# A change to a kernel

A Trainium2 kernel in raw Bass. Each change is traced through the code before it is run; then its result is given, and at the end why.

## The inputs

From the reference program:

~~~python
D_MODEL = 1024
BATCH = 1
SEQ = 512
DEPTH = 1
HEAD_DIM = 64
POOL_WIDTH = D_MODEL // 4
POOL_WINDOWS = (2, 4, 8, 16)
POOL_GROUPS = len(POOL_WINDOWS)
POOL_GROUP_DIM = POOL_WIDTH // POOL_GROUPS
ATTN_WIDTH = D_MODEL - POOL_WIDTH
ATTN_HEADS = ATTN_WIDTH // HEAD_DIM
DILATION_CFG = ((128, 1), (512, 4), (2048, 16))
N_DIL = len(DILATION_CFG)
HEADS_PER_DIL = ATTN_HEADS // N_DIL
ATTN_OUT_WIDTH = HEADS_PER_DIL * HEAD_DIM
IN_PROJ_WIDTH = POOL_WIDTH + 3 * ATTN_WIDTH
OUT_PROJ_WIDTH = POOL_WIDTH + ATTN_OUT_WIDTH
ROT_DIM = HEAD_DIM // 4
ROPE_THETA = 500000.0
D_FF = 11 * D_MODEL // 4
CONV_WIDTH = 3
BLOCK = 128
NORM_EPS = 1e-6
N_MOD = 6
MEM_LEN = 256
CONV_W = 512
ATT_HEADS = 8
ATT_DH = 64
ATT_W = ATT_HEADS * ATT_DH
MOBA_BLOCK = 256
MOBA_TOPK = 3
Q_CHUNK = 16
MEM_HEADS = 4
MEM_DH = 128
MEM_W = MEM_HEADS * MEM_DH
NUM_BUCKETS = 32
MAX_EXACT = NUM_BUCKETS // 2
MAX_DISTANCE = 1024
D_FF_2 = 2816
FFN_CONV_WIDTH = 3
N_BRANCHES = 3
RMS_EPS = 1e-6
NEG = -1e30
def setup_inputs(seed=0):
    out = dict(first_inputs(seed))
    for name, value in second_inputs(seed + 1).items():
        if name != "x":
            out[name + "_2"] = value
    return out
def setup_inputs(seed=0):
    import zlib
    import numpy as np
    out = dict(_drawn_inputs(seed))
    spreads = {}
    factors = {'b_pool': 3.358,
     'conv_b': 5.073,
     'g_mem_2': 8.0,
     'b_gate_2': 8.0,
     'ffn_conv_b_2': 7.692,
     'rel_bias_2': 8.0}
    for name, (base, spread) in spreads.items():
        noise = np.random.default_rng([zlib.crc32(name.encode()), seed]).standard_normal(out[name].shape)
        drawn = base * np.exp(spread * noise) if base else spread * noise
        out[name] = __import__('jax').numpy.asarray(drawn.astype(out[name].dtype))
    for name, factor in factors.items():
        out[name] = (out[name] * factor).astype(out[name].dtype)
    return out
~~~

## The kernel

This version passes the check below. Parts that the changes do not touch are left out, as marked.

~~~python
from contextlib import ExitStack
import concourse.bass as bass
from concourse import mybir
F32 = mybir.dt.float32
F32R = mybir.dt.float32r
I32 = mybir.dt.int32
ACT = mybir.ActivationFunctionType
ALU = mybir.AluOpType
X = mybir.AxisListType.X
P = 128
D = 1024
S = 512
KD = D // P
TT = S // P
UC = 256
D_FF = 2816
KF = D_FF // P
FF_PAIRS = D_FF // UC
EPS = 1e-6
NEG = -1e30
DH = 64
GROUPS = 3
GH = 4
POOL_PAD = 16
WINDOWS = (2, 4, 8, 16)
HEADS2 = 8
MEM = 256
MEM_HEADS = 4
TWO_PI = 6.283185307179586
MAGIC = 12582912.0
BUCKETS = 32
REL = S + P
C_ID = 0
C_PREV, C_CAUSAL, C_BLOCK = 0, 128, 256
C_FREQ, C_SEL, C_RC, C_RW, C_END = 384, 392, 648, 680, 810
VEC = {
# ... lines 37 to 43 left out
}
D_IN, D_OUT, D_UP1, D_DOWN1 = 0, 10, 14, 36
D_IN2, D_BR0, D_KV, D_BR1, D_BR2 = 52, 64, 72, 78, 86
D_OUT2, D_UP2, D_DOWN2, D_END = 94, 98, 120, 136
ADA_W, ADA_K = 512, 4
ADA_ORDER = (2, 0, 3, 1, 4, 5, 6, 7, 8, 9, 10, 11)
ADA_FIRST, ADA_REST = 4, 8
SPREAD_BY = ((0, 1), (2, 1), (0, 2), (1, 1), (0, 3), (2, 2), (0, 4), (1, 2))
DOWN_K = (6, 6, 5, 5)
DOWN_K0 = (0, 6, 12, 17)
def bank_use(d):
    if d <= D_UP1:
        return d // 2
    if d < D_IN2:
        return D_UP1 // 2 + (d - D_DOWN1) // 8
    if d <= D_UP2:
        return D_UP1 // 2 + 2 + (d - D_IN2) // 2
    return D_UP1 // 2 + 2 + (D_UP2 - D_IN2) // 2 + (d - D_DOWN2) // 8
def by_token(d):
    return D_IN < d < D_OUT or D_IN2 + 10 <= d < D_BR0 or d in (D_KV + 2, D_KV + 3)
def reads_whole(d):
    return by_token(d) or d in (D_IN, D_IN2, D_KV)
def pair_of(d):
    if D_DOWN1 <= d < D_IN2:
        return (d - D_DOWN1) // 4 % 2
    if d >= D_DOWN2:
        return (d - D_DOWN2) // 4 % 2
    return d % 2
TILES1 = [(g, b, 2 if g == 0 and b > 0 else 1) for g in range(GROUPS) for b in range(TT)]
# ... lines 73 to 76 left out
SPLITS = {N_PRE1: 0, N_PREF1: 1, N_PRE2: 2, N_MEM: 3, N_PREF2: 4}
RESID = {N_POST1: 0, N_POSTF1: 1, N_POST2: 2, N_POSTF2: 3}
def build(nc, a, out):
    ctx = ExitStack()
    with ctx:
        def sb(name, shape, dt=F32):
            return ctx.enter_context(nc.sbuf_tensor(name, shape, dt))
        def sem(name):
            return ctx.enter_context(nc.semaphore(name))
# ... lines 86 to 93 left out
        ctx.enter_context(nc.sbuf_tensor("front", [P, 3 * KD * S + 16], F32))
# ... lines 95 to 98 left out
        hL = nc.alloc_sbuf_tensor_at("hL", [P, KD, S], F32R, offset=front + 2 * tile_bytes)
        raw = sb("raw", [P, 2, KD, UC])
        WH = sb("WH", [P, 2, KD, UC], F32R)
        WL = sb("WL", [P, 2, KD, UC], F32R)
        base = (nc.sbuf_base + 31) // 32 * 32
        room = nc.sbuf_usable_end - base
        ctx.enter_context(nc.sbuf_tensor("arena", [P, (room - 64) // 4], F32))
        def at(name, shape, kib, dt=F32):
            free = 4
            for n in shape[1:]:
                free *= n
            assert kib * 1024 + free <= room - 64, (name, kib * 1024 + free, room)
            return nc.alloc_sbuf_tensor_at(name, shape, dt, offset=base + int(kib * 1024))
# ... lines 112 to 122 left out
        K = at("K", [P, C_END - P], 99.5)
# ... lines 124 to 171 left out
        ps = ctx.enter_context(nc.psum_tensor("ps", [P, 8, 512], F32))
        scratch = nc.dram_tensor("bias_rows", (HEADS2, P, REL), F32, kind="Internal")
        ident = ident_t[:]
        def v(name, n=0, count=1):
            t, r, _ = VEC[name]
            if isinstance(n, int):
                return vec[:, t, r + n:r + n + count]
            return vec[:, t, bass.ds(n + r, count)]
# ... lines 180 to 189 left out
        hi_done = sem("hi_done")
        lo_done = sem("lo_done")
        pe_seg = sem("pe_seg")
        banks_read = [sem("banks_read0"), sem("banks_read1")]
# ... lines 194 to 270 left out
        def unit(w, n, nk):
            return w[:, n, :].rearrange("p (k n) -> p k n", n=UC), nk
        def unit_source(d):
            if d < D_OUT:
                return unit(a["w_in"], d, KD)
            if d < D_UP1:
                return unit(a["w_out"], d - D_OUT, 4)
            if D_DOWN1 <= d < D_IN2 or d >= D_DOWN2:
                w, r = (a["w_down"], d - D_DOWN1) if d < D_IN2 else (a["w_down_2"], d - D_DOWN2)
                g, q = r // 4, r % 4
                part = w[:, g, UC * DOWN_K0[q]:UC * (DOWN_K0[q] + DOWN_K[q])]
                return part.rearrange("p (k n) -> p k n", n=UC), DOWN_K[q]
            if D_UP1 <= d < D_DOWN1 or D_UP2 <= d < D_DOWN2:
                w, r = (a["w_up"], d - D_UP1) if d < D_IN2 else (a["w_up_2"], d - D_UP2)
                return unit(w, r, KD)
            if d < D_BR0:
                return unit(a["w_in_2"], d - D_IN2, KD)
            if D_KV <= d < D_KV + 4:
                return unit(a["w_mem_kv_2"], d - D_KV, KD)
            if D_KV + 4 <= d < D_BR1:
                return unit(a["w_in_2"], 12 + d - D_KV - 4, KD)
            if d < D_OUT2:
                br, d0, w = next((i, x, y) for i, x, y in (
                    (2, D_BR2, a["w_mem_out_2"]), (1, D_BR1, a["w_attn_out_2"]), (0, D_BR0, a["w_conv_out_2"])) if d >= x)
                j, r = (d - d0) // 2, (d - d0) % 2
                if r == 0:
                    return unit(a["w_in_2"], 14 + 4 * br + j, KD)
                return unit(w, j, 4)
            return unit(a["w_out_2"], d - D_OUT2, KD)
        def split_chunks(d):
            if D_UP1 <= d < D_DOWN1 + 2 or D_UP2 <= d < D_DOWN2 + 2:
                return KD
            return unit_source(d)[1]
        def key_blocks(n):
            return sum(t[2] for t in TILES1[:n])
        def pairs_before(n):
            return sum(1 for t in TILES23[:n] if t[0] == "mem" or t[2] % 2 == 1)
        steps = [("start",)] + [("squares", N_PRE1, k) for k in range(KD)]
        steps += [("ada", 0), ("ada_turn", 0), ("ada", 1), ("ada_turn", 1), ("norm", N_PRE1), ("split", 0)]
# ... lines 310 to 355 left out
        def residual(n, nxt, between=()):
            return [("norm", n), ("resid", n), *between] + [("squares", nxt, k) for k in range(KD)] + [("norm", nxt), ("apply", nxt)]
        steps += with_squares(D_OUT, D_UP1, 1, N_POST1) + residual(N_POST1, N_PREF1) + [("up", 0)]
        steps += with_squares(D_DOWN1, D_IN2, 4, N_POSTF1) + residual(N_POSTF1, N_PRE2)
        for d in range(D_IN2, D_BR0):
            steps += [("seg", d, 0), ("seg", d, 1), ("evac_in2", d), ("split", d + 2)]
            if d == D_IN2 + 6:
                steps += [("bias_load",)]
        def branch(d0):
            out = []
            for d in range(d0, d0 + 8):
                out += [("seg", d, 0), ("seg", d, 1), ("split", d + 2), ("evac_br", d)]
            return out
# ... lines 369 to 389 left out
            tiles += [("lo2", last - 1)]
            out = []
            for i, tile in enumerate(tiles):
                out += [tile]
                for piece in pieces[i * len(pieces) // len(tiles):(i + 1) * len(pieces) // len(tiles)]:
                    out += piece
            return out
        pieces = branch_pieces(D_BR0)
        beside, turned_beside = pieces[-10:-6], pieces[-6:]
        steps += attend(0, len(TILES2), pieces[:-10])
        steps += [("mem_load",)] + sum(beside, []) + sum(turned_beside, [])
        steps += [("squares", N_MEM, k) for k in range(KD)] + [("norm", N_MEM), ("apply", N_MEM)]
        for d in range(D_KV, D_BR1):
            steps += [("seg", d, 0), ("seg", d, 1), ("split", d + 2), ("evac_kv", d)]
        steps += attend(len(TILES2), len(TILES23), branch_pieces(D_BR1))
        for step in branch(D_BR2):
            steps += [step]
            if step[0] == "evac_br" and step[1] % 2 == 1:
                steps += [("merge", step[1] - D_BR2 - 1), ("merge", step[1] - D_BR2)]
        steps += with_squares(D_OUT2, D_UP2, 1, N_POST2) + residual(N_POST2, N_PREF2) + [("up", 1)]
        steps += with_squares(D_DOWN2, D_END, 4, N_POSTF2) + [("norm", N_POSTF2), ("resid", N_POSTF2)]
        def by_residue(t):
            return t.rearrange("p (r i) -> p r i", r=TT)
        def of_residue(t):
            return t.bitcast(F32).rearrange("p (i r) -> p r i", r=TT)
        def wait_x(eng, n, k):
            r = RESID[n]
            if k % 3 == 2:
                eng.wait_ge(x_added[1], 2 * r + k // 3 + 1)
            else:
                eng.wait_ge(x_added[0], 6 * r + k + 1 - (k + 1) // 3)
        def wait_h(eng, n, k):
            eng.wait_ge(h_lo[k % 2], KD // 2 * SPLITS[n] + k // 2 + 1)
        def walk(handlers):
            for step in steps:
                f = handlers.get(step[0])
                if f is not None:
                    f(*step[1:])
        def y_of(d):
            if d < D_UP1:
                return y1, 2 * (d - D_OUT)
            if d < D_IN2:
                return yff, 2 * ((d - D_DOWN1) // 4)
            if d < D_UP2:
                return y2, 2 * (d - D_OUT2)
            return yff, 2 * ((d - D_DOWN2) // 4)
        def banks(d):
            p = pair_of(d)
            return ps[:, 2 * p:2 * p + 2, :]
        norm_source = {
            N_PRE1: (xT, S), N_POST1: (y1, S), N_PREF1: (xT, S), N_POSTF1: (yff, S), N_PRE2: (xT, S),
            N_MEM: (memT, MEM), N_POST2: (y2, S), N_PREF2: (xT, S), N_POSTF2: (yff, S)}
        gains = {
            N_PRE1: colA[:, 0, :], N_POST1: colA[:, 1, :], N_PREF1: colA[:, 2, :], N_POSTF1: colA[:, 3, :],
            N_PRE2: v("g_pre_mix_2", 0, 8), N_MEM: v("g_mem_2", 0, 8), N_POST2: v("g_post_mix_2", 0, 8),
            N_PREF2: v("g_pre_ffn_2", 0, 8), N_POSTF2: v("g_post_ffn_2", 0, 8)}
        shifts = {N_PRE1: mod[:, 0:8], N_PREF1: mod[:, 24:32]}
        y_units = {N_POST1: D_OUT, N_POST2: D_OUT2, N_POSTF1: D_DOWN1, N_POSTF2: D_DOWN2}
        def tile2(n):
            kind, i, h, nb = TILES23[n]
            return (kind, i, h, nb, h // 2, DH * (h % 2)) if kind == "self" else (kind, i, h, nb, h, 0)
        block = ctx.enter_context(nc.Block())
        @block.sync
        def _(sp):
            def load(d):
                src, nk = unit_source(d)
                if d >= 2:
                    sp.wait_ge(lo_done, 2 * (d - 1))
                sp.dma_start(raw[:, d % 2, 0:nk, :], src).then_inc(raw_loaded[d % 2], 16)
            def ada(n):
                if n >= 3:
                    sp.wait_ge(ada_used, n - 2)
                src = a["w_ada"][:, 2 * ADA_ORDER[n // 2] + n % 2, :].rearrange("p (k n) -> p k n", n=ADA_W)
                sp.dma_start(adaw[:, n % 3, :, :], src).then_inc(ada_loaded[n % 3], 16)
            def up(w, d0):
                with sp.Fori(0, FF_PAIRS) as j:
                    for half in range(2):
                        sp.wait_ge(lo_done, j * 4 + 2 * (d0 + half - 1))
                        src = w[:, bass.ds(j * 2 + half, 1), :].rearrange("p o (k n) -> p (o k) n", n=UC)
                        sp.dma_start(raw[:, half, :, :], src).then_inc(raw_loaded[half], 16)
            def dense(d0, d1):
                for d in range(d0, d1):
                    load(d)
            for n in range(2 * ADA_FIRST):
                if n == 4:
                    load(0)
                ada(n)
            load(1)
            for d in range(2, D_OUT):
                ada(2 * ADA_FIRST + 2 * (d - 2))
                ada(2 * ADA_FIRST + 2 * (d - 2) + 1)
                load(d)
            dense(D_OUT, D_UP1)
            up(a["w_up"], D_UP1)
            dense(D_DOWN1, D_UP2)
            up(a["w_up_2"], D_UP2)
            dense(D_DOWN2, D_END)
            for c in range(0, KD, 2):
                wait_x(sp, N_POSTF2, c)
                wait_x(sp, N_POSTF2, c + 1)
                sp.dma_start(out[:, c:c + 2, :], xT[:, c:c + 2, :]).then_inc(out_stored, 16)
            sp.wait_ge(out_stored, 16 * KD // 2)
        @block.gpsimd
        def _(pool):
            def cut(d):
                nk = split_chunks(d)
                for m in range(2):
                    cols = slice(m * P, (m + 1) * P)
                    pool.wait_ge(hi_done, 2 * d + m + 1)
                    pool.tensor_tensor(WL[:, d % 2, 0:nk, cols], raw[:, d % 2, 0:nk, cols],
                                       WH[:, d % 2, 0:nk, cols].bitcast(F32), ALU.subtract).then_inc(lo_done, 1)
            own = [0]
            def link(ins):
                own[0] += 1
                ins.then_inc(pool_own, 1)
                pool.wait_ge(pool_own, own[0])
            def resid(n):
                for k in range(KD):
                    if k % 3 == 2:
                        continue
                    if n == N_POST1 and k == 0:
                        pool.wait_ge(x_back, 16)
                    pool.wait_ge(delta_ready, KD * RESID[n] + k + 1)
                    pool.tensor_tensor(xT[:, k, :], xT[:, k, :], dl[:, k % 4, :], ALU.add).then_inc(x_added[0], 1)
            def apply(n, k0=0, k1=KD):
                w = norm_source[n][1]
                hi, lo = (memH, memL) if n == N_MEM else (hH, hL)
                for k in range(k0 + 1, k1, 2):
                    pool.wait_ge(h_hi, KD * SPLITS[n] + k + 1)
                    pool.tensor_tensor(lo[:, k, :], dl[:, k % 4, 0:w], hi[:, k, :].bitcast(F32), ALU.subtract
                                       ).then_inc(h_lo[1], 1)
            def up(f):
                d0 = (D_UP1, D_UP2)[f]
                with pool.Fori(0, FF_PAIRS) as j:
                    for half in range(2):
                        pool.wait_ge(hi_done, j * 4 + 2 * (d0 + 2 + half + 1))
                        pool.tensor_tensor(WL[:, half, :, :], raw[:, half, :, :],
                                           WH[:, half, :, :].bitcast(F32), ALU.subtract).then_inc(lo_done, 2)
            def spread_lo_tiles():
                pool.wait_ge(pe_seg, 8)
                pool.wait_ge(spread_hi, KD)
                for k in (1, 5):
                    wait_h(pool, N_PRE1, k)
                    pool.tensor_copy(by_residue(hpL[:, k, :]), of_residue(hL[:, k, :])).then_inc(spread_lo[2], 1)
            def windows():
                pool.wait_ge(banks_read[0], 1)
                pool.wait_ge(k_loaded, 32)
                for k in (KD - 2, KD - 1):
                    wait_h(pool, N_PRE1, k)
                end = POOL_PAD + S
                for m in range(2):
                    A, B = win[:, 0, :], win[:, 1, :]
                    link(pool.tensor_tensor(A[:, 1:end], u[:, m, 1:end], u[:, m, 0:end - 1], ALU.add))
                    link(pool.tensor_tensor(B[:, 3:end], A[:, 3:end], A[:, 1:end - 2], ALU.add))
                    if m == 1:
                        link(pool.tensor_tensor(A[:, 7:end], B[:, 7:end], B[:, 3:end - 4], ALU.add))
                        link(pool.tensor_tensor(B[:, 15:end], A[:, 15:end], A[:, 7:end - 8], ALU.add))
                    for half, t in ((0, A), (1, B)):
                        r = slice(64 * half, 64 * half + 64)
                        rc = K[r, C_RC + 16 * m:C_RC + 16 * m + 16]
                        link(pool.tensor_tensor(t[r, 16:32], t[r, 16:32], rc, ALU.mult))
                        pool.tensor_tensor(u[r, m, 16:32], t[r, 16:32], u[r, m, 16:32], ALU.subtract).then_inc(pool_mixed, 1)
                        link(pool.tensor_scalar(t[r, 32:end], t[r, 32:end], K[r, C_RW + m:C_RW + m + 1], None, ALU.mult))
                        pool.tensor_tensor(u[r, m, 32:end], t[r, 32:end], u[r, m, 32:end], ALU.subtract).then_inc(pool_mixed, 1)
                    pool.wait_ge(pool_mixed, 4 * m + 4)
            walk({"split": cut, "spread_lo": spread_lo_tiles, "windows": windows, "resid": resid, "apply": apply, "up": up})
        @block.scalar
        def _(sc):
            own = [0]
            def link(ins):
                own[0] += 1
                ins.then_inc(act_own, 1)
                sc.wait_ge(act_own, own[0])
            def start():
                sc.dma_start(vec[:], a["vec"]).then_inc(vec_loaded, 16)
                sc.dma_start(ident_t[:], a["table"][:, C_ID:C_ID + P]).then_inc(k_loaded, 16)
                sc.dma_start(xT[:], a["x"]).then_inc(x_loaded, 16)
                sc.dma_start(K[:], a["table"][:, P:C_END]).then_inc(k_loaded, 16)
                sc.dma_start(posi[:], a["positions"]).then_inc(pos_loaded, 16)
                sc.dma_start(wpool[:], a["w_pool"].rearrange("(m g) c d -> (g c) m d", g=2)).then_inc(wpool_loaded, 16)
                sc.wait_ge(vec_loaded, 16)
                sc.activation(small[:, 0:8], v("c", 0, 8), ACT.Exp, scale=-1.0).then_inc(silu_exp, 1)
            def trig_tables():
                sc.wait_ge(angle_ready, 2)
                sc.activation(sinT[:].rearrange("p g t f -> p (g t) f"), trig[:, 2, :, :], ACT.Sin).then_inc(trig_ready, 1)
                sc.activation(cosT[:].rearrange("p g t f -> p (g t) f"), trig[:, 3, :, :], ACT.Sin).then_inc(trig_ready, 1)
            def split(d):
                r = d
                nk = split_chunks(d)
                sc.wait_ge(raw_loaded[r % 2], 16 * (r // 2 + 1))
                for m in range(2):
                    cols = slice(m * P, (m + 1) * P)
                    if d >= 2:
                        sc.wait_ge(pe_seg, 2 * (d - 2) + (2 if reads_whole(d - 2) else m + 1))
                    sc.activation(WH[:, d % 2, 0:nk, cols], raw[:, d % 2, 0:nk, cols], ACT.Copy).then_inc(hi_done, 1)
            def squares(n, k):
                src, w = norm_source[n]
                m = KD * n + k
                if n == N_PRE1:
                    sc.wait_ge(x_loaded, 16)
                elif n == N_MEM:
                    sc.wait_ge(mem_loaded, 16)
                elif n in y_units:
                    d = y_units[n] + (k // 2 if n in (N_POST1, N_POST2) else 4 * (k // 2))
                    sc.wait_ge(banks_read[pair_of(d)], bank_use(d) + 1)
# ... lines 595 to 602 left out
            def norm(n):
                c = norm_source[n][1] // P
                sc.wait_ge(var_ready, n + 1)
                sc.activation(nt[:, 0, 4:4 + c], nt[:, 0, 0:c], ACT.Sqrt).then_inc(std_ready, 1)
# ... lines 607 to 616 left out
            def spread_hi_tile(k):
                if k == 0:
                    sc.wait_ge(h_hi, KD)
                sc.activation(by_residue(hpH[:, k, :]), of_residue(hH[:, k, :]), ACT.Copy).then_inc(spread_hi, 1)
            def spread_lo_tiles():
                sc.wait_ge(pe_seg, 8)
                sc.wait_ge(spread_hi, KD)
                for k in (3, 7):
                    wait_h(sc, N_PRE1, k)
                    sc.activation(by_residue(hpL[:, k, :]), of_residue(hL[:, k, :]), ACT.Copy).then_inc(spread_lo[1], 1)
# ... lines 627 to 642 left out
            def turn(e):
                dst = qT if e % 2 == 0 else kT
                for hp in range(2):
                    sc.wait_ge(turned, 2 * e + hp + 1)
                    sc.activation(dst[:, 2 * (e // 2) + hp, :], ps[:, 5 + hp, :], ACT.Copy).then_inc(turn_read, 1)
            def pool_step():
                for m in range(2):
# ... lines 650 to 652 left out
                    for half in range(2):
                        r = slice(64 * half, 64 * half + 64)
                        ins = sc.activation(win[r, m, 0:S], ps[r, 2 * m + half, :], ACT.Identity,
                                            bias=small[r, 16 + m:17 + m], scale=v("pool_scale", m)[r, :])
# ... lines 657 to 666 left out
            def mid(n):
                if n >= 2:
                    sc.wait_ge(pv_done, n - 1)
                for kb in range(TILES1[n][2]):
                    sc.wait_ge(pt_done, key_blocks(n) + kb + 1)
                    sc.activation(PT1[:, n % 2, kb, :], ps[:, 6, :], ACT.Copy).then_inc(pt_read, 1)
            def combine():
                sc.wait_ge(gap_ready, 1)
                sc.activation(alpha[:], alpha[:], ACT.Exp, scale=DH ** -0.5).then_inc(gap_exp, 1)
                for hp in range(2):
                    sc.wait_ge(attn_ready, hp + 1)
                    sc.activation(hH[:, 2 + hp, :], comb[:, 0, :], ACT.Copy).then_inc(cat_hi, 1)
            def evac_y(d):
                sc.wait_ge(pe_seg, 2 * d + 2)
                y, c = y_of(d)
                if d == D_DOWN1 + 3:
                    sc.wait_ge(rrow_stored, 16)
                sc.activation(y[:, c:c + 2, :], banks(d), ACT.Copy).then_inc(banks_read[pair_of(d)], 1)
            def up(f):
                d0 = (D_UP1, D_UP2)[f]
                t0 = 4 * FF_PAIRS if f else 0
                with sc.Fori(0, FF_PAIRS) as j:
                    def cut(half):
                        d = d0 + 2 + half
                        sc.wait_ge(raw_loaded[half], j * 16 + 16 * (d // 2 + 1))
                        sc.wait_ge(pe_seg, j * 4 + 2 * (d - 2) + 2)
                        sc.activation(WH[:, half, :, :], raw[:, half, :, :], ACT.Copy).then_inc(hi_done, 2)
                    def seed(m, half):
                        if f == 0:
                            w2, b = v("conv_w", j * 2 + (44 + m)), v("conv_b", j * 2 + m)
                        else:
                            c = j * 2 + (22 * half + m)
                            w2, b = v("ffn_conv_w_2b", c), v("ffn_conv_b_2", c)
                        sc.activation(act[:, 2 * half + m, :], ps[:, 2 * half + m, :], ACT.Identity,
                                      bias=b, scale=w2).then_inc(seeded, 1)
                    sc.wait_ge(hid_lo, j * 2 + (2 + 2 * FF_PAIRS * f))
                    sc.wait_ge(pe_seg, j * 4 + 2 * d0 + 1)
                    seed(0, 0)
                    sc.wait_ge(pe_seg, j * 4 + 2 * d0 + 2)
                    seed(1, 0)
                    cut(0)
                    for m in range(2):
                        sc.wait_ge(gate_conv, j * 2 + (m + 3 + 2 * FF_PAIRS * f))
                        sc.activation(act[:, m, :], act[:, m, :], ACT.Gelu_apprx_tanh).then_inc(gelu_done, 1)
                    if f == 1:
                        for m in range(2):
                            sc.wait_ge(pe_seg, j * 4 + 2 * d0 + 3 + m)
                            seed(m, 1)
                    cut(1)
                    for m in range(2):
                        sc.wait_ge(hid_ready, j * 2 + (m + 3 + 2 * FF_PAIRS * f))
                        sc.activation(hidH[:, bass.ds(j * 2 + m, 1), :], act[:, m:m + 1, :], ACT.Copy).then_inc(hid_hi, 1)
            def bias_fetch():
                sc.wait_ge(alpha_spread, 2)
                sc.dma_start(hot[:], a["hot"]).then_inc(hot_loaded, 16)
                sc.dma_start(rel[:], a["rel_bias_2"]).then_inc(hot_loaded, 16)
            def bias_rows():
                sc.wait_ge(rrow_ready, 2)
                sc.dma_start(scratch.ap(), rrow[:].unsqueeze(1).broadcast_to([HEADS2, P, REL])).then_inc(rrow_stored, 16)
# ... lines 726 to 790 left out
            def mem_load():
                sc.wait_ge(pv2_done, len(TILES2))
                sc.dma_start(memT[:], a["mem_2"]).then_inc(mem_loaded, 16)
# ... lines 794 to 803 left out
            def merge(c):
                sc.wait_ge(merged_ready, 16 + c + 1)
                sc.activation(mgH[:, c, :], merged[:, c, :], ACT.Copy).then_inc(m_hi, 1)
# ... lines 807 to 813 left out
        def _(ve):
            own = [0]
            def link(ins):
                own[0] += 1
                ins.then_inc(dve_own, 1)
                ve.wait_ge(dve_own, own[0])
# ... lines 820 to 852 left out
            def ada(n):
                if n == 0:
                    ve.wait_ge(cact_ready, 1)
                elif n == ADA_FIRST:
                    ve.wait_ge(scaled, KD)
                total = ps[:, 6 if n < ADA_FIRST else 4, :]
                for k in range(KD):
                    piece = 2 * n + k // ADA_K
                    if k % ADA_K == 0:
                        ve.wait_ge(ada_loaded[piece % 3], 16 * (piece // 3 + 1))
                    w, c = adaw[:, piece % 3, k % ADA_K, :], small[:, 32 + k:33 + k]
                    if k == 0:
                        ins = ve.tensor_scalar(total, w, c, None, ALU.mult)
                    elif k < KD - 1:
                        ins = ve.scalar_tensor_tensor(out=total, in0=w, scalar=c, in1=total, op0=ALU.mult, op1=ALU.add)
                    else:
                        if n >= 2:
                            ve.wait_ge(ada_turned, n - 1)
                        ins = ve.scalar_tensor_tensor(out=acc[:, n % 2, :], in0=w, scalar=c, in1=total, op0=ALU.mult, op1=ALU.add)
                    if k % ADA_K < ADA_K - 1:
                        link(ins)
                    else:
                        ins.then_inc(ada_used, 1)
                        ve.wait_ge(ada_used, piece + 1)
                ve.sem_inc(ada_summed, 1)
            def ada_end(part):
                if part < 2:
# ... lines 880 to 882 left out
                    ve.wait_ge(mod_summed, 2 * part + 2)
                    ks = slice(4 * part, 4 * part + 4)
                    ve.scalar_tensor_tensor(out=colA[:, 0, ks], in0=mod[:, 8 + 4 * part:12 + 4 * part], scalar=1.0,
                                            in1=v("g_pre_mix", 4 * part, 4), op0=ALU.add, op1=ALU.mult).then_inc(mod_ready, 1)
                    ve.wait_ge(mod_ready, part + 1)
# ... lines 888 to 911 left out
            def apply(n, k0=0, k1=KD):
                src, w = norm_source[n]
                hi, lo = (memH, memL) if n == N_MEM else (hH, hL)
                for k in range(k0, k1 + 2):
# ... lines 916 to 921 left out
                    if i >= k0 and i % 2 == 0:
                        ve.wait_ge(h_hi, KD * SPLITS[n] + i + 1)
                        ve.tensor_tensor(lo[:, i, :], dl[:, i % 4, 0:w], hi[:, i, :].bitcast(F32), ALU.subtract
                                         ).then_inc(h_lo[0], 1)
            def resid(n):
# ... lines 927 to 937 left out
            def spread_lo_tiles():
                ve.wait_ge(pe_seg, 8)
                ve.wait_ge(spread_hi, KD)
                for k in (0, 2, 4, 6):
                    wait_h(ve, N_PRE1, k)
                    ve.tensor_copy(by_residue(hpL[:, k, :]), of_residue(hL[:, k, :])).then_inc(spread_lo[0], 1)
            def evac_in(d):
                if d == 0:
                    for k in (KD - 2, KD - 1):
                        wait_h(ve, N_PRE1, k)
                    ve.memset(u[:, :, 0:POOL_PAD], 0.0).then_inc(pads_zero, 1)
            def turn(e):
# ... lines 950 to 961 left out
                link(ins)
                ve.tensor_tensor(t1, rope[:, 0, :, :, :], rope[:, 1, :, :, :], ALU.subtract).then_inc(rope_done, 1)
                ve.tensor_tensor(t2, rope[:, 2, :, :, :], rope[:, 3, :, :, :], ALU.add).then_inc(rope_done, 1)
            def pool_step():
                for m in range(2):
                    ve.wait_ge(cat_hi, m + 1)
                    ve.tensor_tensor(hL[:, m, :], win[:, m, 0:S], hH[:, m, :].bitcast(F32), ALU.subtract).then_inc(cat_lo, 1)
            def front(n):
                g, b, nk = TILES1[n]
# ... lines 971 to 997 left out
            def combine():
# ... lines 999 to 1001 left out
                wide = [GH, GROUPS, S]
                ve.tensor_tensor(alpha[:], stats[:, 0, :, :], amax[:, 0, :].unsqueeze(1).broadcast_to(wide), ALU.subtract
                                 ).then_inc(gap_ready, 1)
                ve.wait_ge(gap_exp, 1)
# ... lines 1006 to 1011 left out
                for hp in range(2):
# ... lines 1013 to 1021 left out
                    ve.wait_ge(cat_hi, 3 + hp)
                    ve.tensor_tensor(hL[:, 2 + hp, :], comb[:, 0, :], hH[:, 2 + hp, :].bitcast(F32), ALU.subtract
                                     ).then_inc(cat_lo, 1)
            def up(f):
                d0 = (D_UP1, D_UP2)[f]
                done = 2 * FF_PAIRS * f
                own0 = own[0]
                per = 2 + 2 * f
                with ve.Fori(0, FF_PAIRS) as j:
                    n = [0]
                    def conv(m, half):
                        t, z = act[:, 2 * half + m, :], ps[:, 2 * half + m, :]
                        if f == 0:
                            w1, w0 = v("conv_w", j * 2 + (22 + m)), v("conv_w", j * 2 + m)
                            ve.wait_ge(seeded, j * 2 + (m + 1))
                        else:
                            w1, w0 = v("ffn_conv_w_2", j * 2 + (44 + 22 * half + m)), v("ffn_conv_w_2", j * 2 + (22 * half + m))
                            ve.wait_ge(seeded, j * 4 + (2 * FF_PAIRS + 2 * half + m + 1))
                        n[0] += 1
                        ve.scalar_tensor_tensor(out=t[:, 1:S], in0=z[:, 0:S - 1], scalar=w1, in1=t[:, 1:S],
                                                op0=ALU.mult, op1=ALU.add).then_inc(dve_own, 1)
                        ve.wait_ge(dve_own, j * per + (own0 + n[0]))
                        return ve.scalar_tensor_tensor(out=t[:, 2:S], in0=z[:, 0:S - 2], scalar=w0, in1=t[:, 2:S],
                                                       op0=ALU.mult, op1=ALU.add)
                    conv(0, 0).then_inc(gate_conv, 1)
                    conv(1, 0).then_inc(gate_conv, 1)
                    if f == 1:
                        conv(0, 1).then_inc(val_conv, 1)
                        conv(1, 1).then_inc(val_conv, 1)
                        ve.wait_ge(val_conv, j * 2 + 4)
                    for m in range(2):
                        ve.wait_ge(gelu_done, j * 2 + (m + 1 + done))
                        if f == 0:
                            ve.wait_ge(pe_seg, j * 4 + 2 * d0 + 3 + m)
                            other = ps[:, 2 + m, :]
                        else:
                            other = act[:, 2 + m, :]
                        ve.tensor_tensor(act[:, m, :], act[:, m, :], other, ALU.mult).then_inc(hid_ready, 1)
                    for m in range(2):
                        ve.wait_ge(hid_hi, j * 2 + (m + 1 + done))
                        ve.tensor_tensor(hidL[:, bass.ds(j * 2 + m, 1), :], act[:, m:m + 1, :],
                                         hidH[:, bass.ds(j * 2 + m, 1), :].bitcast(F32), ALU.subtract).then_inc(hid_lo, 1)
                    assert n[0] == per
                own[0] += per * FF_PAIRS
            def bias_rows():
                ve.wait_ge(rel_done, 1)
                ve.tensor_tensor(rrow[:, 0:S], ps[0:HEADS2, 6, :], hot[0:HEADS2, REL:REL + S], ALU.add).then_inc(rrow_ready, 1)
                ve.tensor_tensor(rrow[:, S:REL], ps[0:HEADS2, 7, 0:P], hot[0:HEADS2, REL + S:2 * REL], ALU.add
                                 ).then_inc(rrow_ready, 1)
            def evac_in2(d):
# ... lines 1072 to 1082 left out
                elif kind == 2:
# ... lines 1084 to 1099 left out
                    for m in range(2):
                        c = 2 * j + m
                        ve.wait_ge(conv_hi, c + 1)
                        ve.tensor_tensor(bufAL[:, c, :], sq[:, m, :], bufAH[:, c, :].bitcast(F32), ALU.subtract
                                         ).then_inc(conv_lo, 1)
            def evac_br(d):
# ... lines 1106 to 1142 left out
                                     ).then_inc(negm2_ready, 1)
            def mid2(n):
                w = P * tile2(n)[3]
                ve.wait_ge(exp2_done, n + 1)
                link(ve.reciprocal(md2[:, 2, n:n + 1], md2[:, 1, n:n + 1]))
                ve.tensor_scalar(S2[:, n % 2, 0:w], S2[:, n % 2, 0:w], md2[:, 2, n:n + 1], None, ALU.mult
                                 ).then_inc(p2_scaled, 1)
            def lo2(n):
                kind, i, h, _, c, row = tile2(n)
                if kind == "self" and row == 0:
                    return
                hi, lo = (bufBH, bufBL) if kind == "self" else (bufAH, bufAL)
                q = slice(i * P, (i + 1) * P)
                ve.wait_ge(o2_hi, pairs_before(n) + 1)
                ve.tensor_tensor(lo[:, c, q], ps[:, 7, 0:P], hi[:, c, q].bitcast(F32), ALU.subtract).then_inc(o2_lo, 1)
            def merge(c):
                ve.wait_ge(m_hi, c + 1)
                ve.tensor_tensor(mgL[:, c, :], merged[:, c, :], mgH[:, c, :].bitcast(F32), ALU.subtract).then_inc(m_lo, 1)
            walk({"start": start, "trig": trig_angles, "ada": ada, "ada_end": ada_end, "norm": norm, "apply": apply, "resid": resid, "evac_in": evac_in,
                  "spread_lo": spread_lo_tiles, "rope": turn, "pool": pool_step, "front": front, "back": back,
                  "combine": combine, "up": up,
                  "bias_rows": bias_rows, "evac_in2": evac_in2, "evac_br": evac_br, "front2": front2, "mid2": mid2,
                  "lo2": lo2, "merge": merge})
        @block.tensor
        def _(pe):
            def ada_turn(n):
                pe.wait_ge(ada_summed, n + 1)
                bank = 3 if n < ADA_FIRST else 7
                for m in range(ADA_W // P):
                    col = ADA_W // P * ADA_ORDER[n] + m
                    mm = pe.matmul(ps[:, bank, col:col + 1], acc[:, n % 2, m * P:(m + 1) * P], ones[:, 0:1], start=True, stop=True)
                mm.then_inc(ada_turned, 1)
            def squares(n, k):
                w = norm_source[n][1]
                if n == 0 and k == 0:
                    pe.wait_ge(ones_ready, 1)
                if k == 0 and n:
                    pe.wait_ge(var_ready, n)
                pe.wait_ge(sq_ready, KD * n + k + 1)
                pe.matmul(ps[:, 5, 0:w], ones[:], sq[:, k % 2, 0:w], start=(k == 0), stop=(k == KD - 1)
                          ).then_inc(ss_added, 1)
            def norm(n):
                pe.wait_ge(diag_ready, n + 1)
                for t in range(norm_source[n][1] // P):
                    mm = pe.matmul(ps[:, 4, t * P:(t + 1) * P], ones[:], nt[:, 1, t * P:(t + 1) * P], start=True, stop=True)
                mm.then_inc(rstd_ready, 1)
            def product(out, lhs, rhs, first, last):
                for i, (x, y) in enumerate(((0, 0), (0, 1), (1, 0))):
                    mm = pe.matmul(out, lhs[x], rhs[y], start=(first and i == 0), stop=(last and i == 2))
                return mm
            def source_of(d):
                if D_DOWN1 <= d < D_IN2 or d >= D_DOWN2:
                    return hidH, hidL
                for d0, buf in ((D_BR0, (bufAH, bufAL)), (D_BR1, (bufBH, bufBL)), (D_BR2, (bufAH, bufAL))):
                    if d0 <= d < d0 + 8 and (d - d0) % 2:
                        return buf
                if D_KV <= d < D_KV + 4:
                    return memH, memL
                if D_OUT2 <= d < D_UP2:
                    return mgH, mgL
                return (hpH, hpL) if 3 < d < D_OUT else (hH, hL)
            first_of = {D_IN: N_PRE1, D_IN2: N_PRE2, D_KV: N_MEM}
            def seg(d, m, k_from=0, k_to=None):
                p = pair_of(d)
                down = D_DOWN1 <= d < D_IN2 or d >= D_DOWN2
                q = ((d - D_DOWN1) % 4 if d < D_IN2 else (d - D_DOWN2) % 4) if down else 0
                if k_from == 0 and not (m == 1 and reads_whole(d)):
                    pe.wait_ge(lo_done, 2 * d + (2 if reads_whole(d) else m + 1))
                if m == 0 and k_from == 0:
                    if q == 0 and bank_use(d) > 0:
                        pe.wait_ge(banks_read[p], bank_use(d))
                    if d == 4:
                        pe.wait_ge(spread_hi, KD)
                    if d == D_OUT:
                        pe.wait_ge(cat_lo, 4)
                    if d in (D_DOWN1, D_DOWN2):
                        pe.wait_ge(hid_lo, 2 + (1 if d == D_DOWN1 else 2) * 2 * FF_PAIRS)
                    if d == D_BR0 + 1:
                        pe.wait_ge(conv_lo, 4)
                    if d == D_BR1 + 1:
                        pe.wait_ge(o2_lo, pairs_before(len(TILES2)))
                    if d == D_BR2 + 1:
                        pe.wait_ge(o2_lo, pairs_before(len(TILES23)))
                    if d == D_OUT2:
                        pe.wait_ge(m_lo, KD)
                src = source_of(d)
                _, nk = unit_source(d)
                k0 = DOWN_K0[q] if down else 0
                s = d % 2
                if not by_token(d):
                    w = MEM if D_KV <= d < D_KV + 4 else S
                    if d in first_of and m == 1:
                        return
                    for k in range(k_from, nk if k_to is None else k_to):
                        if d in first_of:
                            wait_h(pe, first_of[d], k)
                        for half in (0, 1) if d in first_of else (m,):
                            cols = slice(half * P, (half + 1) * P)
                            mm = product(ps[:, 2 * p + half, 0:w], (WH[:, s, k, cols], WL[:, s, k, cols]),
                                         (src[0][:, k0 + k, :], src[1][:, k0 + k, :]),
                                         k == 0 and q == 0, k == nk - 1 and (not down or q == 3))
                            if d in first_of and k == nk - 1 and half == 0:
                                mm.then_inc(pe_seg, 1)
                else:
                    tiles = (m,) if d >= D_KV else (2 * m, 2 * m + 1)
                    for t in tiles:
                        o = ps[:, 2 * p + m, t % 2 * UC:t % 2 * UC + UC] if d < D_KV else ps[:, 2 * p + m, 0:UC]
                        for k in range(nk):
                            if d == 4 and t == 0:
                                pe.wait_ge(spread_lo[SPREAD_BY[k][0]], SPREAD_BY[k][1])
                            mm = product(o, (src[0][:, k, P * t:P * t + P], src[1][:, k, P * t:P * t + P]),
                                         (WH[:, s, k, :], WL[:, s, k, :]), k == 0, k == nk - 1)
                if k_to is None or k_to == nk:
                    mm.then_inc(pe_seg, 1)
            def turn(e):
                pe.wait_ge(rope_done, 2 * e + 2)
                for hp in range(2):
                    if e:
                        pe.wait_ge(turn_read, 2 * (e - 1) + hp + 1)
                    for t in range(TT):
                        mm = pe.transpose(ps[:, 5 + hp, t * P:(t + 1) * P], qtok[:, e % 2, t, hp * P:(hp + 1) * P], ident)
                    mm.then_inc(turned, 1)
            def pool_step():
                pe.wait_ge(wpool_loaded, 16)
                pe.wait_ge(banks_read[0], 5)
                pe.wait_ge(banks_read[1], 5)
                pe.wait_ge(pool_mixed, 8)
                for m in range(2):
                    for half in range(2):
                        r = slice(64 * half, 64 * half + 64)
                        mm = pe.matmul(ps[r, 2 * m + half, :], wpool[r, m, :], u[r, m, POOL_PAD:], start=True, stop=True)
                    mm.then_inc(pool_done, 1)
            def front(n):
                g, b, nk = TILES1[n]
                pe.wait_ge(turn_read, 12)
                if n:
                    pe.wait_ge(s_read, n)
                k0 = P * (b - 1) if nk == 2 else P * b
                for q in range(2):
                    for e in range(2):
                        r = slice(64 * e, 64 * e + 64)
                        mm = pe.matmul(ps[:, 4 + e, 256 * q:256 * q + P * nk], qT[r, 2 * g + q, P * b:P * b + P],
                                       kT[r, 2 * g + q, k0:k0 + P * nk], start=True, stop=True)
                mm.then_inc(s_done, 1)
            def mid(n):
                pe.wait_ge(exp_done, GH * (n + 1))
                for kb in range(TILES1[n][2]):
                    i = key_blocks(n) + kb
                    if i:
                        pe.wait_ge(pt_read, i)
                    for x in range(GH):
                        mm = pe.transpose(ps[:, 6, P * x:P * x + P],
                                          S1[:, n % 2, x // 2, x % 2, P * kb:P * kb + P], ident)
                    mm.then_inc(pt_done, 1)
            def back(n):
                g, b, nk = TILES1[n]
                pe.wait_ge(pt_read, key_blocks(n + 1))
                if n:
                    pe.wait_ge(pv_read, 2 * n)
                else:
                    pe.wait_ge(mod_ready, 5)
                pe.wait_ge(banks_read[pair_of(3 + 3 * g)], bank_use(3 + 3 * g) + 1)
                for q in range(2):
                    for e in range(2):
                        h = 2 * q + e
                        for kb in range(nk):
                            pe.matmul(ps[64 * e:64 * e + 64, 7, P * q:P * q + P],
                                      V1[:, b - nk + 1 + kb, g, DH * h:DH * h + DH],
                                      PT1[:, n % 2, kb, P * (2 * e + q):P * (2 * e + q) + P],
                                      start=(kb == 0), stop=(kb == nk - 1))
                for i in range(2):
                    mm = pe.transpose(ps[0:GH, 7, P * (2 + i):P * (3 + i)], md[:, n, i, :], ident)
                mm.then_inc(pv_done, 1)
            def combine():
                pe.wait_ge(alpha_ready, 1)
                pe.wait_ge(pool_val, 4)
                for hp in range(2):
                    for g in range(GROUPS):
                        mm = pe.matmul(ps[:, 4 * (1 - hp) + g, :], K[0:GH, C_SEL + P * hp:C_SEL + P * hp + P],
                                       alpha[:, g, :], start=True, stop=True)
                    mm.then_inc(alpha_spread, 1)
            def up(f):
                d0 = (D_UP1, D_UP2)[f]
                done = 2 * FF_PAIRS * f
                first = (N_PREF1, N_PREF2)[f]
                pe.wait_ge(banks_read[0], bank_use(d0))
                pe.wait_ge(banks_read[1], bank_use(d0))
                with pe.Fori(0, FF_PAIRS) as j:
                    for half in range(2):
                        pe.wait_ge(lo_done, j * 4 + 2 * (d0 + half + 1))
                        if half == 0:
                            pe.wait_ge(gate_conv, j * 2 + (2 + done))
                        elif f == 0:
                            pe.wait_ge(hid_ready, j * 2 + 2)
                        else:
                            pe.wait_ge(val_conv, j * 2 + 2)
                        def tile(k, m):
                            cols = slice(m * P, (m + 1) * P)
                            mm = product(ps[:, 2 * half + m, :], (WH[:, half, k, cols], WL[:, half, k, cols]),
                                         (hH[:, k, :], hL[:, k, :]), k == 0, k == KD - 1)
                            if k == KD - 1:
                                mm.then_inc(pe_seg, 1)
                        if half == 0:
                            for k in range(KD):
                                wait_h(pe, first, k)
                                tile(k, 0)
                                tile(k, 1)
                        else:
                            for m in range(2):
                                for k in range(KD):
                                    tile(k, m)
            def bias_rows():
                pe.wait_ge(hot_loaded, 32)
                pe.matmul(ps[0:HEADS2, 6, :], rel[:], hot[:, 0:S], start=True, stop=True)
                pe.matmul(ps[0:HEADS2, 7, 0:P], rel[:], hot[:, S:REL], start=True, stop=True).then_inc(rel_done, 1)
            def front2(n):
                kind, i, h, nb, c, row = tile2(n)
                if n >= 2:
                    pe.wait_ge(exp2_done, n - 1)
                qs = slice(i * P, (i + 1) * P)
                if kind == "self":
                    if n == 0:
                        pe.wait_ge(banks_read[0], bank_use(D_BR0))
                        pe.wait_ge(banks_read[1], bank_use(D_BR0 + 1))
                    r = slice(row, row + DH)
                    mm = pe.matmul(ps[:, 4 + n % 2, 0:P * nb], q2[r, c, qs], k2[r, c, 0:P * nb], start=True, stop=True)
                else:
                    if n == len(TILES2):
                        pe.wait_ge(banks_read[0], bank_use(D_BR1))
                        pe.wait_ge(banks_read[1], bank_use(D_BR1 + 1))
                    mm = pe.matmul(ps[:, 4 + n % 2, 0:MEM], qm[:, c, qs], mk[:, c, :], start=True, stop=True)
                mm.then_inc(s2_done, 1)
            def mid2(n):
                nb = tile2(n)[3]
                pe.wait_ge(p2_scaled, n + 1)
                if n:
                    pe.wait_ge(pt2_read, n)
                for b in range(nb):
                    mm = pe.transpose(ps[:, 6, P * b:P * b + P], S2[:, n % 2, P * b:P * b + P], ident)
                mm.then_inc(pt2_done, 1)
            def back2(n):
                kind, i, h, nb, c, row = tile2(n)
                pe.wait_ge(pt2_read, n + 1)
                if pairs_before(n):
                    pe.wait_ge(o2_lo, pairs_before(n))
                for b in range(nb):
                    if kind == "self":
                        out, val = ps[row:row + DH, 7, 0:P], V2[:, b, DH * h:DH * h + DH]
                    else:
                        out, val = ps[:, 7, 0:P], mv[:, b, P * h:P * h + P]
                    mm = pe.matmul(out, val, PT2[:, n % 2, P * b:P * b + P], start=(b == 0), stop=(b == nb - 1))
                mm.then_inc(pv2_done, 1)
            walk({"ada_turn": ada_turn, "squares": squares, "norm": norm, "seg": seg, "turn": turn, "pool": pool_step, "front": front,
                  "mid": mid, "back": back, "combine": combine, "up": up, "bias_rows": bias_rows, "front2": front2,
                  "mid2": mid2, "back2": back2})
def tables():
    import numpy as np
# ... lines 1400 to 1410 left out
    for g, w in enumerate(WINDOWS):
        r = slice(64 * (g % 2), 64 * (g % 2) + 64)
        k[r, C_RC + 16 * (g // 2):C_RC + 16 * (g // 2) + 16] = 1.0 / np.minimum(np.arange(16) + 1.0, w)
        k[r, C_RW + g // 2] = 1.0 / w
# ... lines 1415 to 1422 left out
def kernel(**inputs):
    import numpy as np
    import concourse.bacc as bacc
    from concourse.bass_utils import run_bass_kernel_spmd
    def packed(w, cols, width=UC, k_parts=1):
        w = np.asarray(w)
        w = w.reshape(w.shape[-2], w.shape[-1])
        nk = w.shape[0] // P
        t = np.stack([w[:, c:c + width] for c in cols]).reshape(len(cols), k_parts, nk // k_parts, P, width)
        return np.ascontiguousarray(t.transpose(3, 0, 1, 2, 4)).reshape(P, len(cols) * k_parts, nk // k_parts * width)
    nc = bacc.Bacc("TRN2", target_bir_lowering=False, num_devices=1)
    arrays, aps, given = {}, {}, {}
# ... lines 1435 to 1453 left out
    given.update(vec=vec, x=x, mem_2=mem, positions=np.concatenate([near, far, far], axis=1),
                 w_pool=np.asarray(inputs["w_pool"]).reshape(4, DH, DH),
                 rel_bias_2=np.asarray(inputs["rel_bias_2"]).reshape(BUCKETS, HEADS2), table=table, hot=hot)
    for name, t in given.items():
        arrays[name + "_dram"] = np.ascontiguousarray(t)
        aps[name] = nc.dram_tensor(name + "_dram", t.shape, mybir.dt.from_np(t.dtype), kind="ExternalInput").ap()
    out = nc.dram_tensor("out_dram", (P, KD, S), F32, kind="ExternalOutput").ap()
# ... lines 1461 to 1464 left out
~~~

## The check

Each version is built for the chip and then run in the instruction-level simulator with its race detector on. The run must end, and the outputs must be finite and agree with the reference within bounds. A version can fail by a data race, a semaphore race, a deadlock, NaN or inf, wrong values, a read of memory that it has not written, or a refusal by the build. The simulator fills memory that was never written with NaN and refuses most reads of bytes that still belong to an earlier tile.

## Change 1, to the kernel above

~~~diff
--- before.py
+++ after.py
@@ -454,7 +454,7 @@
             def load(d):
                 src, nk = unit_source(d)
                 if d >= 2:
-                    sp.wait_ge(lo_done, 2 * (d - 1))
+                    sp.wait_ge(lo_done, 4 * (d - 1))
                 sp.dma_start(raw[:, d % 2, 0:nk, :], src).then_inc(raw_loaded[d % 2], 16)
             def ada(n):
                 if n >= 3:
@@ -464,7 +464,7 @@
             def up(w, d0):
                 with sp.Fori(0, FF_PAIRS) as j:
                     for half in range(2):
-                        sp.wait_ge(lo_done, j * 4 + 2 * (d0 + half - 1))
+                        sp.wait_ge(lo_done, j * 8 + 4 * (d0 + half - 1))
                         src = w[:, bass.ds(j * 2 + half, 1), :].rearrange("p o (k n) -> p (o k) n", n=UC)
                         sp.dma_start(raw[:, half, :, :], src).then_inc(raw_loaded[half], 16)
             def dense(d0, d1):
@@ -496,8 +496,9 @@
                 for m in range(2):
                     cols = slice(m * P, (m + 1) * P)
                     pool.wait_ge(hi_done, 2 * d + m + 1)
-                    pool.tensor_tensor(WL[:, d % 2, 0:nk, cols], raw[:, d % 2, 0:nk, cols],
-                                       WH[:, d % 2, 0:nk, cols].bitcast(F32), ALU.subtract).then_inc(lo_done, 1)
+                    for ks in (slice(0, nk // 2), slice(nk // 2, nk)):
+                        pool.tensor_tensor(WL[:, d % 2, ks, cols], raw[:, d % 2, ks, cols],
+                                           WH[:, d % 2, ks, cols].bitcast(F32), ALU.subtract).then_inc(lo_done, 1)
             own = [0]
             def link(ins):
                 own[0] += 1
@@ -523,8 +524,9 @@
                 with pool.Fori(0, FF_PAIRS) as j:
                     for half in range(2):
                         pool.wait_ge(hi_done, j * 4 + 2 * (d0 + 2 + half + 1))
-                        pool.tensor_tensor(WL[:, half, :, :], raw[:, half, :, :],
-                                           WH[:, half, :, :].bitcast(F32), ALU.subtract).then_inc(lo_done, 2)
+                        for k in range(0, KD, 2):
+                            pool.tensor_tensor(WL[:, half, k:k + 2, :], raw[:, half, k:k + 2, :],
+                                               WH[:, half, k:k + 2, :].bitcast(F32), ALU.subtract).then_inc(lo_done, 1)
             def spread_lo_tiles():
                 pool.wait_ge(pe_seg, 8)
                 pool.wait_ge(spread_hi, KD)
@@ -1207,7 +1209,7 @@
                 down = D_DOWN1 <= d < D_IN2 or d >= D_DOWN2
                 q = ((d - D_DOWN1) % 4 if d < D_IN2 else (d - D_DOWN2) % 4) if down else 0
                 if k_from == 0 and not (m == 1 and reads_whole(d)):
-                    pe.wait_ge(lo_done, 2 * d + (2 if reads_whole(d) else m + 1))
+                    pe.wait_ge(lo_done, 4 * d + (4 if reads_whole(d) else 2 * m + 2))
                 if m == 0 and k_from == 0:
                     if q == 0 and bank_use(d) > 0:
                         pe.wait_ge(banks_read[p], bank_use(d))
@@ -1329,7 +1331,7 @@
                 pe.wait_ge(banks_read[1], bank_use(d0))
                 with pe.Fori(0, FF_PAIRS) as j:
                     for half in range(2):
-                        pe.wait_ge(lo_done, j * 4 + 2 * (d0 + half + 1))
+                        pe.wait_ge(lo_done, j * 8 + 4 * (d0 + half + 1))
                         if half == 0:
                             pe.wait_ge(gate_conv, j * 2 + (2 + done))
                         elif f == 0:
~~~

### Trace

1. Hunks in order.
 - `load`: the wait goes from `2 * (d - 1)` to `4 * (d - 1)` on `lo_done`; it guards the DMA into `raw[:, d % 2]`.
 - sync `up`: the wait becomes `j * 8 + 4 * (d0 + half - 1)`; it guards the DMA into `raw[:, half]`.
 - `cut`: each column half m becomes two subtractions, over `slice(0, nk // 2)` and `slice(nk // 2, nk)`, each adding 1 to `lo_done`; it touches WL, raw and WH.
 - gpsimd `up`: one subtraction adding 2 becomes four of two chunks each, each adding 1.
 - `seg`: the wait becomes `4 * d + (4 if reads_whole(d) else 2 * m + 2)`.
 - tensor `up`: the wait becomes `j * 8 + 4 * (d0 + half + 1)`.
 - No buffer, bank or semaphore is new.

2. What does one unit now add to `lo_done`? In `cut`, two values of m times two slices is 4. In gpsimd `up`, `range(0, KD, 2)` with KD = 8 gives k = 0, 2, 4, 6, so 4 increments of 1. Formerly these were 2 and 2. Both producers therefore agree on 4 per unit, and no printed increment of `lo_done` remains elsewhere: the vector handler list has no "split", and scalar's `split` adds to `hi_done` only.

3. Do the slices cover every chunk? `split_chunks` gives 8, 4, 6 or 5.
 - For nk = 8: 0..3 and 4..7. For nk = 4: 0..1 and 2..3. For nk = 6: 0..2 and 3..5.
 - For nk = 5, the odd case from `DOWN_K = (6, 6, 5, 5)`: `nk // 2` is 2, so 0..1 and 2..4; chunk 4 is covered and no slice is empty.
 - In gpsimd `up`, 0:2, 2:4, 4:6 and 6:8 cover all 8 chunks.
 The bytes written per unit equal those of the old single instruction.

4. Are the operands legal? Three SBUF operands on gpsimd, fp32-sized, the same 128 partitions from dim 0, and the slices start at whole chunks, so every start is a multiple of 4 bytes. `WH[:, half, k:k + 2, :].bitcast(F32)` keeps the element size. PSUM is not touched. These forms are sub-slices of the same three tensors, with the partition dimension whole.

5. Is raw refilled too early in `load`? Unit d takes the slot of unit d-2. Units 0..d-2 are d-1 units, hence `4 * (d - 1)`.
 - d = 2 waits for 4: all of unit 0, both halves of both m.
 - d = 13 waits for 48: units 0..11 whole.
 - d = 36 (D_DOWN1) waits for 140: units 0..34.
 - d = 135 waits for 536: units 0..133 whole.
 The scalar reads of raw precede, since each subtraction waits on `hi_done`. Exact at every point.

6. Sync `up`, d0 = 14. Trip j = 0, half 0 loads unit 14 and waits for 4 * 13 = 52, units 0..12. Trip 5, half 1: 40 + 56 = 96; the unit is 25, needing unit 23, that is 24 units = 96. Trip 10, half 1: 80 + 56 = 136; the unit is 35, needing unit 33, 34 units = 136. For d0 = 98, trip 10, half 1: 80 + 4 * 98 = 472; unit 119 needs 117, 118 units = 472. The register step 8 matches two units per trip.

7. Can `seg` start on a half-written WL? For a unit not read whole, m = 0 waits for 4d + 2. Pool emits in the order m = 0 low, m = 0 high, m = 1 low, m = 1 high, so +2 means both chunk halves of columns 0..127.
 - d = 10 (`D_OUT`): waits of 42 and 44.
 - Whole readers (d = 0, 1..9 by `reads_whole`, 52, 72 and so on) wait for 4d + 4 and use all of WL.
 - d = 38, with nk = 5: m = 0 waits for 154, after slices 0..1 and 2..4 of m = 0.
 Could the +2 come from increments out of order? The Trainium skill's PSUM page calls the GpSimdE queue strict FIFO. But its GPSIMD page says consecutive Pool instructions are not a barrier between the Q7 cores; completion requires all eight. So does the second instruction's increment say anything about the first? Each core runs its own share in order, so when all eight have completed the later instruction, all eight have completed the earlier one. Counting from one engine stays sound, and every counted instruction precedes in that same stream.

8. Do the four neighbouring subtractions depend on one another across cores? They write disjoint chunks and read raw and WH, which scalar and DMA wrote before the `hi_done` wait. None reads WL. No own-semaphore wait is needed between them.

9. Tensor `up`, d0 = 14. Trip 0, half 0: 4 * 15 = 60, units 0..14. Trip 5, half 1: 40 + 64 = 104, units 0..25, and the unit read is 14 + 10 + 1 = 25. Trip 10, half 1: 80 + 64 = 144, units 0..35. Does anything block progress? Gpsimd in trip j cuts units d0 + 2 + 2j + half; units 14 and 15 come from earlier "split" steps, whose emission for this stretch sits in the left-out `with_squares`. The unchanged `hi_done` wait in gpsimd `up`, `j * 4 + 2 * (d0 + 2 + half + 1)`, already requires that. Trip 0 of PE needs only those two units; trip 1, half 0 needs 17 units, 68, and gpsimd trip 0 half 0 supplies exactly the 17th. No wait exceeds what is available.

10. Hand-over after `up`: gpsimd's last trip, j = 10, cuts units 36 and 37, bringing the total to 152 = 4 * 38. Then `load(38)` needs 148, and `seg(36, 0)` waits for 146, `seg(36, 1)` for 148. Units 36 and 37 have nk = 6, and chunks 6..7 of raw hold an earlier unit's weights: written memory, and their results are not read because `seg` loops to nk. The piece k = 6 still adds its 1.

11. Does WH get overwritten while the new pieces read it? `split(d)` waits for `pe_seg` of `2 * (d - 2) + m + 1`; that segment waited for both slices of column half m in unit d-2. In scalar `up`, `cut` waits for `pe_seg` of both segments of d-2, and PE had waited for all four pieces. WL overwriting is ordered through `hi_done`, set only after that wait. Both orders close.

12. Remaining consumers of `lo_done`: every printed wait has been rescaled (two on sync, two on tensor). Whether a left-out line waits on it cannot be seen; raw, WH and WL are separate buffers outside the arena, and the printed stages that touch them are all covered. The top value is 4 * 136 = 544, below the 16 * 68 = 1088 that `raw_loaded` already reaches.

13. Weighing: no fault stands. The riskiest access is the PE read of WL in `seg` with m = 0 at 4d + 2; it is closed by the slice order in `cut`, two increments per m, with completion requiring all cores. The forecast is a pass, with a left-out wait on `lo_done` as the small remaining doubt.

Verdict before the run: it passes the check (chance of passing: 95 in 100).

### Result

The version failed with a data race.

~~~text
RaceCondition: Single-core race (core 0)
READ(WL) without proper synchronization with prior op WRITE(WL) which is Pool instruction #190, but this READ is only synchronized with Pool instructions through #189.
Prior Instruction I-600 :  PL TensorTensor out=[dt.float32r@WL_set+1024:[[4096, 128], [1, 512]]] in=[dt.float32@raw_set+1024:[[4096, 128], [1, 512]], dt.float32@WH_set+1024:[[4096, 128], [1, 512]]] op=AluOpType.subtract  update:S[lo_done]++1
Current Instruction I-6255 :  PE Matmult out=[dt.float32@ps_set:[[4096, 128], [1, 512]]] in=[dt.float32r@hidH_83_set+2048:[[11264, 128], [1, 512]], dt.float32r@WL_set+1024:[[4096, 128], [1, 128]]] start_tensor_calc=False stop_tensor_calc=False tile_size=(128, 128) tile_position=(0, 0) 
~~~

## Trying a fix

The message puts the write, Pool #190, at `WL_set+1024` with 512 elements: slot 0, chunks 4 and 5 over both column halves, so the piece k = 4 of gpsimd `up`. The read takes chunk 4 of `hidH`, columns 0..127: `seg(d, 0)` at d = `D_DOWN1` = 36. Units 0..35 give 144, and 4 * 36 + 2 = 146 covers only pieces k = 0 and k = 2, which is #189. `cut` fills column half 0 first; `up` goes by chunk pairs, and its `lo_done` increments of 1 made 146 reachable early. Before, one increment of 2 forced the whole unit. Units 37, 120 and 121 share the slip. Their segments must wait for all four pieces; widening the wait in `seg` leaves the new pieces as they are.

~~~diff
--- before.py
+++ after.py
@@ -1210,5 +1210,6 @@
                 q = ((d - D_DOWN1) % 4 if d < D_IN2 else (d - D_DOWN2) % 4) if down else 0
                 if k_from == 0 and not (m == 1 and reads_whole(d)):
-                    pe.wait_ge(lo_done, 4 * d + (4 if reads_whole(d) else 2 * m + 2))
+                    whole = reads_whole(d) or d in (D_DOWN1, D_DOWN1 + 1, D_DOWN2, D_DOWN2 + 1)
+                    pe.wait_ge(lo_done, 4 * d + (4 if whole else 2 * m + 2))
                 if m == 0 and k_from == 0:
                     if q == 0 and bank_use(d) > 0:
~~~

Units 36, 37, 120 and 121 now start at 148, 152, 484 and 488, after all four pieces, so every chunk read is covered. No deadlock should arise: gpsimd `up` reaches these counts without needing a segment of those units, and m = 1 already waited for them. Other units keep the column order of `cut`, and refills are unchanged. The remaining risk is a second fault hidden behind the first, in the later stages, or in a left-out line. Chance of passing: 94 in 100.

The patched version passed the check.

The run confirms that the wider wait closes the race and that no deadlock or wrong value follows; the patched version was not run on a chip. It cures the fault and keeps every split. "Must wait for all four pieces" is too strong: with nk = 6 these units read chunks 0..5, so three pieces, `4 * d + 3`, would do. Reordering gpsimd `up` by column half would be another place. Neither alternative was run.

## Why change 1 failed

The rule is code arithmetic: a count promises only the pieces it counts. The wait `2 * m + 2` suits a producer that finishes one column half per two increments; gpsimd `up` never does. Before the change one instruction added 2, so the wait of 73 was met only at 74, with everything written. On a chip nothing else orders this read: `hid_lo` follows vector and scalar work that waits for none of these pieces, so PE may take stale WL.

The trace in hindsight. Step 7 went wrong. "Pool emits in the order m = 0 low, m = 0 high" holds for `cut` and was applied to every `seg` wait. Its samples, d = 10 and d = 38, are both cut by `cut`.

Step 10 held the case. It named 36 and 37 as cut by `up`, then listed "`seg(36, 0)` waits for 146" without asking which chunks two pieces of `range(0, KD, 2)` had written. Setting `k:k + 2, :` beside `cols` in `seg`, for k = 4, would have shown the gap. Step 13 closed its riskiest access by the same order.

Step 11's "that segment waited for both slices of column half m" is false in the failing version for m = 0 of 36, 37, 120 and 121. For 36 and 37 the overwriting of WH is held by `raw_loaded` instead, since `load(38)` and `load(39)` wait for 148 and 152, after all their pieces; the patched version does not need that detour.

To carry over. When one instruction with a semaphore increment is split into several, list for each waiter which bytes each partial count covers. Where two producers split along different axes, redo it for units that one cuts and the other's reader consumes.
